# A change to a kernel

A Trainium2 kernel in Tile for eight cores. Each change is traced through the code before it is run; then its result is given, and at the end why.

## The reference

~~~python
import jax, jax.numpy as jnp
from jax import lax
import numpy as np
D_MODEL = 2048
BATCH = 1
SEQ = 256
DEPTH = 1
CHUNK = 64
N_LEFT_CHUNKS = 8
BAND = (N_LEFT_CHUNKS + 1) * CHUNK
ATT_WIDTH = D_MODEL // 2
ATT_HEADS = 8
ATT_HEAD_DIM = ATT_WIDTH // ATT_HEADS
MAX_REL = 128
REL_SIZE = 2 * MAX_REL + 1
GRN_WIDTH = D_MODEL - ATT_WIDTH
GRN_HEADS = 8
GRN_KEY_DIM = GRN_WIDTH // GRN_HEADS
GRN_VAL_DIM = GRN_WIDTH // GRN_HEADS
MIX_WIDTH = ATT_WIDTH + GRN_WIDTH
IN_COLS = 3 * ATT_WIDTH + 4 * GRN_WIDTH
D_FF = -(-8 * D_MODEL // (3 * 256)) * 256
EPS = 1e-6
kernel_name = "hybrid_chunk_attn_hgrn2_block"
def rmsnorm(x, gain):
    xf = x.astype(jnp.float32)
    y = xf * lax.rsqrt(jnp.mean(xf * xf, axis=-1, keepdims=True) + EPS)
    return (y * gain.astype(jnp.float32)).astype(x.dtype)
def chunk_band_attention(q, k, v, rel_bias):
    B, S, H, Dh = q.shape
    n_chunks = S // CHUNK
    qc = q.reshape(B, n_chunks, CHUNK, H, Dh)
    pad = ((0, 0), (N_LEFT_CHUNKS * CHUNK, 0), (0, 0), (0, 0))
    kp = jnp.pad(k, pad).reshape(B, n_chunks + N_LEFT_CHUNKS, CHUNK, H, Dh)
    vp = jnp.pad(v, pad).reshape(B, n_chunks + N_LEFT_CHUNKS, CHUNK, H, Dh)
    band_idx = jnp.arange(n_chunks)[:, None] + jnp.arange(N_LEFT_CHUNKS + 1)[None, :]
    kb = kp[:, band_idx].reshape(B, n_chunks, BAND, H, Dh)
    vb = vp[:, band_idx].reshape(B, n_chunks, BAND, H, Dh)
    scores = jnp.einsum('bcqhd,bckhd->bhcqk', qc, kb,
                        preferred_element_type=jnp.float32) * (Dh ** -0.5)
    dist = N_LEFT_CHUNKS * CHUNK + jnp.arange(CHUNK)[:, None] - jnp.arange(BAND)[None, :]
    rel_idx = jnp.clip(dist, -MAX_REL, MAX_REL) + MAX_REL
    bias = rel_bias.astype(jnp.float32)[:, rel_idx]
    scores = scores + bias[None, :, None]
    key_chunk = (jnp.arange(n_chunks)[:, None] - N_LEFT_CHUNKS
                 + jnp.arange(BAND)[None, :] // CHUNK)
    valid = key_chunk >= 0
    scores = jnp.where(valid[None, None, :, None, :], scores, jnp.finfo(jnp.float32).min)
    p = jax.nn.softmax(scores, axis=-1).astype(v.dtype)
    out = jnp.einsum('bhcqk,bckhd->bcqhd', p, vb)
    return out.reshape(B, S, H, Dh)
def hgrn2_mixer(q_raw, f_raw, i_val, g_raw, lb, gnorm_gain):
    B, S, _ = q_raw.shape
    n_chunks = S // CHUNK
    dtype = q_raw.dtype
    q = jax.nn.silu(q_raw.astype(jnp.float32))
    lbf = lb.astype(jnp.float32)
    f = lbf + (1.0 - lbf) * jax.nn.sigmoid(f_raw.astype(jnp.float32))
    k = 1.0 - f
    shp_k = (B, n_chunks, CHUNK, GRN_HEADS, GRN_KEY_DIM)
    q = q.reshape(shp_k)
    k = k.reshape(shp_k)
    b = jnp.cumsum(jnp.log(f).reshape(shp_k), axis=2)
    b_last = b[:, :, -1:]
    v = i_val.astype(jnp.float32).reshape(B, n_chunks, CHUNK, GRN_HEADS, GRN_VAL_DIM)
    q_dec = q * jnp.exp(b)
    a = jnp.einsum('bcthk,bcshk->bchts', q_dec, k * jnp.exp(-b))
    causal = jnp.tril(jnp.ones((CHUNK, CHUNK), dtype=bool))
    a = jnp.where(causal, a, 0.0)
    o_intra = jnp.einsum('bchts,bcshv->bcthv', a, v)
    u = jnp.einsum('bcshk,bcshv->bchkv', k * jnp.exp(b_last - b), v)
    decay = jnp.exp(b_last[:, :, 0])
    def step(state, inp):
        u_c, d_c = inp
        return d_c[..., None] * state + u_c, state
    s0 = jnp.zeros((B, GRN_HEADS, GRN_KEY_DIM, GRN_VAL_DIM), jnp.float32)
    _, s_start = lax.scan(step, s0, (jnp.swapaxes(u, 0, 1), jnp.swapaxes(decay, 0, 1)))
    s_start = jnp.swapaxes(s_start, 0, 1)
    o_inter = jnp.einsum('bcthk,bchkv->bcthv', q_dec, s_start)
    o = (o_intra + o_inter).reshape(B, S, GRN_HEADS, GRN_VAL_DIM)
    o = o * lax.rsqrt(jnp.mean(o * o, axis=-1, keepdims=True) + EPS) * gnorm_gain.astype(jnp.float32)
    o = o.reshape(B, S, GRN_HEADS * GRN_VAL_DIM) * jax.nn.silu(g_raw.astype(jnp.float32))
    return o.astype(dtype)
def setup_float32(seed: int = 0) -> dict:
    key = jax.random.key(0)
    ks = jax.random.split(key, 16)
    f32 = jnp.float32
    x = jax.random.normal(ks[0], (BATCH, SEQ, D_MODEL), f32)
    norm1_gain = 1.0 + 0.02 * jax.random.normal(ks[1], (DEPTH, D_MODEL), f32)
    w_in = jax.random.normal(ks[2], (DEPTH, D_MODEL, IN_COLS), f32) * D_MODEL ** -0.5
    rel_bias = 0.1 * jax.random.normal(ks[3], (DEPTH, ATT_HEADS, REL_SIZE), f32)
    lower_bounds = 0.1 * jax.random.normal(ks[4], (DEPTH + 1, GRN_WIDTH), f32)
    grn_norm_gain = 1.0 + 0.02 * jax.random.normal(ks[5], (DEPTH, GRN_VAL_DIM), f32)
    attn_out_gain = 1.0 + 0.02 * jax.random.normal(ks[6], (DEPTH, ATT_WIDTH), f32)
    w_out = jax.random.normal(ks[7], (DEPTH, MIX_WIDTH, D_MODEL), f32) * MIX_WIDTH ** -0.5
    norm2_gain = 1.0 + 0.02 * jax.random.normal(ks[8], (DEPTH, D_MODEL), f32)
    w_gate = jax.random.normal(ks[9], (DEPTH, D_MODEL, D_FF), f32) * D_MODEL ** -0.5
    w_up = jax.random.normal(ks[10], (DEPTH, D_MODEL, D_FF), f32) * D_MODEL ** -0.5
    w_down = jax.random.normal(ks[11], (DEPTH, D_FF, D_MODEL), f32) * D_FF ** -0.5
    final_gain = 1.0 + 0.02 * jax.random.normal(ks[12], (D_MODEL,), f32)
    return {"x": x, "norm1_gain": norm1_gain, "w_in": w_in, "rel_bias": rel_bias,
            "lower_bounds": lower_bounds, "grn_norm_gain": grn_norm_gain,
            "attn_out_gain": attn_out_gain, "w_out": w_out, "norm2_gain": norm2_gain,
            "w_gate": w_gate, "w_up": w_up, "w_down": w_down, "final_gain": final_gain}
def reference_float32(x, norm1_gain, w_in, rel_bias, lower_bounds, grn_norm_gain, attn_out_gain,
              w_out, norm2_gain, w_gate, w_up, w_down, final_gain):
    B, S, _ = x.shape
    lb_all = jnp.cumsum(jax.nn.softmax(lower_bounds.astype(jnp.float32), axis=0), axis=0)
    for l in range(DEPTH):
        h = rmsnorm(x, norm1_gain[l])
        proj = h @ w_in[l]
        o1 = ATT_WIDTH
        q_a = proj[..., 0:o1].reshape(B, S, ATT_HEADS, ATT_HEAD_DIM)
        k_a = proj[..., o1:2 * o1].reshape(B, S, ATT_HEADS, ATT_HEAD_DIM)
        v_a = proj[..., 2 * o1:3 * o1].reshape(B, S, ATT_HEADS, ATT_HEAD_DIM)
        base = 3 * ATT_WIDTH
        q_r = proj[..., base:base + GRN_WIDTH]
        f_r = proj[..., base + GRN_WIDTH:base + 2 * GRN_WIDTH]
        i_r = proj[..., base + 2 * GRN_WIDTH:base + 3 * GRN_WIDTH]
        g_r = proj[..., base + 3 * GRN_WIDTH:base + 4 * GRN_WIDTH]
        attn = chunk_band_attention(q_a, k_a, v_a, rel_bias[l]).reshape(B, S, ATT_WIDTH)
        attn = rmsnorm(attn, attn_out_gain[l])
        rec = hgrn2_mixer(q_r, f_r, i_r, g_r, lb_all[l], grn_norm_gain[l])
        mixed = jnp.concatenate([attn, rec.astype(attn.dtype)], axis=-1)
        x = x + (mixed @ w_out[l]).astype(x.dtype)
        h2 = rmsnorm(x, norm2_gain[l])
        ff = jax.nn.silu(h2 @ w_gate[l]) * (h2 @ w_up[l])
        x = x + (ff @ w_down[l]).astype(x.dtype)
    return rmsnorm(x, final_gain)
_drawn_inputs = setup_float32
def setup_float32(seed=0):
    import zlib
    import numpy as np
    out = dict(_drawn_inputs(seed))
    spreads = {}
    factors = {'lower_bounds': 8.0,
     'grn_norm_gain': 6.814,
     'attn_out_gain': 4.566,
     'norm2_gain': 4.718,
     'final_gain': 2.903}
    for name, (base, spread) in spreads.items():
        noise = np.random.default_rng([zlib.crc32(name.encode()), seed]).standard_normal(out[name].shape)
        drawn = base * np.exp(spread * noise) if base else spread * noise
        out[name] = __import__('jax').numpy.asarray(drawn.astype(out[name].dtype))
    for name, factor in factors.items():
        out[name] = (out[name] * factor).astype(out[name].dtype)
    return out
def setup_inputs():
    return {k: jnp.asarray(v).astype(jnp.bfloat16) for k, v in setup_float32(0).items()}
def reference(**inputs):
    out = reference_float32(**{k: v.astype(jnp.float32) for k, v in inputs.items()})
    return jax.tree.map(lambda v: v.astype(jnp.bfloat16), out)
~~~

## The kernel

This version passes the check below.

~~~python
import concourse.bass as bass
from concourse import mybir
BF = mybir.dt.bfloat16
F32 = mybir.dt.float32
U8 = mybir.dt.uint8
ACT = mybir.ActivationFunctionType
ALU = mybir.AluOpType
AXX = mybir.AxisListType.X
EPS = 1e-6
G8 = [list(range(8))]
A8 = ("core_a", "core_b", "hbm")
SCALE = 128 ** -0.5
def input_shard_spec():
    return {
        "rel_bias": (None, A8, None),
        "lower_bounds": (None, A8),
        "attn_out_gain": (None, A8),
        "w_out": (None, None, A8),
        "norm2_gain": (None, A8),
        "w_gate": (None, None, A8),
        "w_up": (None, None, A8),
        "w_down": (None, None, A8),
        "final_gain": (A8,),
    }
def kernel(tc, ins, outs):
    nc = tc.nc
    with tc.sbuf_pool(name="sb", bufs=1) as sb, tc.psum_pool(name="ps", bufs=8) as pp:
        _body(tc, nc, ins, outs, sb, pp)
def _body(tc, nc, ins, outs, sb, pp):
    def bank(dt=F32):
        return pp.tile([128, 512 if dt == F32 else 1024], dt, name="bank", tag="bank")
    def T(name, shape, dt=BF, tag=None):
        return sb.tile(shape, dt, name=name, **({"tag": tag} if tag else {}))
    V, A, P, PE, SP = nc.vector, nc.scalar, nc.gpsimd, nc.tensor, nc.sync
    A.preload_act_table_set("natural_log_exp_and_others")
    x = ins["x"][0]
    xs = T("xs", [128, 2, 2048])
    xsf = xs[:].rearrange("p h c -> p (h c)")
    xv = x.rearrange("(h p) c -> p h c", p=128)
    pid = SP.partition_id()
    par = pid % 2
    pr = pid // 2
    wv = ins["w_in"][0].rearrange("(k p) c -> p k c", p=128)
    winb = T("winb", [128, 3, 16, 256])
    win = [winb[:, r] for r in range(3)]
    wg_own = T("wgown", [128, 16, 128])
    tbase = [4096 - par * 1024, par * 1024, 5120 - par * 3072]
    qoff = [((pr + 3 - r) % 4) * 256 for r in range(3)]
    col = [SP.snap(tbase[r] + qoff[r]) for r in range(3)]
    gcol = SP.snap(pid * 128 + 6144)
    def load_win(r, k0, k1):
        SP.dma_start(out=win[r][:, k0:k1, :], in_=wv[:, k0:k1, bass.ds(col[r], 256)])
    for c in range(4):
        SP.dma_start(out=xs[:, :, c * 512:(c + 1) * 512], in_=xv[:, :, c * 512:(c + 1) * 512])
        load_win(0, 4 * c, 4 * c + 4)
    for r in (1, 2):
        for c in range(4):
            load_win(r, 4 * c, 4 * c + 4)
    xown_s = T("xown_s", [128, 2, 256])
    SP.dma_start(out=xown_s[:], in_=xv[:, :, bass.ds(SP.snap(pid * 256), 256)])
    for c in range(2):
        SP.dma_start(out=wg_own[:, 8 * c:8 * c + 8, :], in_=wv[:, 8 * c:8 * c + 8, bass.ds(gcol, 128)])
    wo = T("wo", [128, 16, 256])
    wov = ins["w_out"][0].rearrange("(k p) c -> p k c", p=128)
    for c in range(4):
        SP.dma_start(out=wo[:, 4 * c:4 * c + 4, :], in_=wov[:, 4 * c:4 * c + 4, :])
    wgu = T("wgu", [128, 16, 2, 704])
    gv = ins["w_gate"][0].rearrange("(k p) c -> p k c", p=128)
    uv = ins["w_up"][0].rearrange("(k p) c -> p k c", p=128)
    for c in range(8):
        SP.dma_start(out=wgu[:, 2 * c:2 * c + 2, 0, :], in_=gv[:, 2 * c:2 * c + 2, :])
        SP.dma_start(out=wgu[:, 2 * c:2 * c + 2, 1, :], in_=uv[:, 2 * c:2 * c + 2, :])
    wl = xsf[:, 0:2048].rearrange("p (k c) -> p k c", k=16)
    wd = winb[:].rearrange("p r k c -> p (r k c)").rearrange("p (r b c) -> p r b c", r=8, b=6)
    dv = ins["w_down"][0].rearrange("(r q) c -> r q c", q=704)
    g1 = T("g1", [128, 16])
    A.dma_start(out=g1[:], in_=ins["norm1_gain"][0].rearrange("(k p) -> p k", p=128))
    lbr = T("lbr", [128, 2])
    A.dma_start(out=lbr[:], in_=ins["lower_bounds"].rearrange("r p -> p r"))
    gn = T("gn", [128, 1])
    A.dma_start(out=gn[:], in_=ins["grn_norm_gain"].rearrange("o p -> p o"))
    ag = T("ag", [128, 1])
    A.dma_start(out=ag[:], in_=ins["attn_out_gain"].rearrange("o p -> p o"))
    g2 = T("g2", [128, 2])
    A.dma_start(out=g2[:], in_=ins["norm2_gain"][0].rearrange("(b p) -> p b", p=128))
    fg = T("fg", [128, 256])
    fgsrc = ins["final_gain"]
    A.dma_start(out=fg[:], in_=fgsrc[:].rearrange("(o c) -> o c", o=1).broadcast_to([128, 256]))
    rext = nc.dram_tensor("rext", [512], BF)
    rb = ins["rel_bias"][0]
    P.dma_start(out=rext[0:257].rearrange("(o c) -> o c", o=1), in_=rb[0:1, 0:257])
    P.dma_start(out=rext[257:512].rearrange("(c o) -> c o", o=1), in_=rb[0:1, 256:257].broadcast_to([255, 1]))
    hk = T("hk", [128, 2, 128])
    for b in range(2):
        src = rext[1 + 128 * b:1 + 128 * b + 128]
        hsrc = bass.AP(tensor=src.tensor, offset=src.offset, ap=[[1, 128], [1, 128]])
        P.dma_start(out=hk[:, b, :], in_=hsrc)
    identf = T("identf", [128, 128], F32)
    P.memset(identf[:], 0.0)
    P.affine_select(out=identf[:], in_=identf[:], compare_op=ALU.not_equal, fill=1.0, base=0,
                    pattern=[[-1, 128]], channel_multiplier=1)
    ident = T("ident", [128, 128])
    V.tensor_copy(ident[:], identf[:])
    anti = T("anti", [128, 128])
    P.memset(anti[:], 0.0)
    P.affine_select(out=anti[:], in_=anti[:], compare_op=ALU.not_equal, fill=128 ** 0.5, base=-127,
                    pattern=[[1, 128]], channel_multiplier=1)
    ones = T("ones", [128, 128])
    V.memset(ones[:], 1.0)
    ones8 = T("ones8", [8, 128], F32)
    V.memset(ones8[:], 1.0)
    mq = T("mq", [1, 128])
    V.memset(mq[:], 0.0)
    V.memset(mq[:, 0:64], 1.0)
    mk = T("mk", [1, 128])
    V.memset(mk[:], 0.0)
    V.memset(mk[:, 64:128], -1e30)
    cmf = T("cmf", [128, 128], F32)
    V.memset(cmf[:], 1.0)
    P.affine_select(out=cmf[:], in_=cmf[:], compare_op=ALU.is_ge, fill=0.0, base=0,
                    pattern=[[1, 128]], channel_multiplier=-1)
    cm = T("cm", [128, 128], U8)
    V.tensor_copy(cm[:], cmf[:])
    V.memset(cm[0:64, 64:128], 0)
    cmask = T("cmask", [128, 256], F32)
    V.memset(cmask[:], 1.0)
    for c in range(4):
        V.memset(cmask[:, 64 * c:64 * c + 1], 0.0)
    lbe = T("lbe", [128, 4], F32)
    V.tensor_tensor(lbe[:, 0:1], lbr[:, 1:2], lbr[:, 0:1], op=ALU.subtract)
    A.activation(lbe[:, 0:1], lbe[:, 0:1], ACT.Exp)
    V.tensor_scalar(lbe[:, 0:1], lbe[:, 0:1], 1.0, None, op0=ALU.add)
    V.reciprocal(lbe[:, 1:2], lbe[:, 0:1])
    V.tensor_scalar(lbe[:, 2:3], lbe[:, 1:2], -1.0, 1.0, op0=ALU.mult, op1=ALU.add)
    gnf = T("gnf", [128, 1], F32)
    V.tensor_copy(gnf[:], gn[:])
    agf = T("agf", [128, 1], F32)
    V.tensor_copy(agf[:], ag[:])
    epsb = T("epsb", [128, 1], F32)
    V.memset(epsb[:], EPS)
    def rsqrt_mean(out, in_, n, tmp):
        p = out.shape[0]
        A.activation(tmp, in_, ACT.Ln, bias=epsb[0:p, :], scale=1.0 / n)
        A.activation(out, tmp, ACT.Exp, scale=-0.5)
    xtb = T("xtb", [128, 2064], F32)
    xt = xtb[:, 0:2048].bitcast(BF).rearrange("p (k t) -> p k t", k=16)
    ss1 = T("ss1", [128, 2, 4], F32)
    junk = T("junk", [128, 512])
    for c in range(4):
        pt = bank(BF)
        ptv = pt[:].rearrange("p (k h t) -> p k h t", k=4, h=2)
        for k in range(4):
            for h in range(2):
                cc = (4 * c + k) * 128
                PE.transpose(ptv[:, k, h, :], xs[:, h, cc:cc + 128], ident[:])
        V.tensor_tensor(xt[:, 4 * c:4 * c + 4, :], pt[:].rearrange("p (k t) -> p k t", k=4),
                        g1[:, 4 * c:4 * c + 4].unsqueeze(2).broadcast_to([128, 4, 256]), op=ALU.mult)
        for h in range(2):
            A.activation(junk[:], xs[:, h, c * 512:(c + 1) * 512], ACT.Square, accum_out=ss1[:, h, c:c + 1])
    s1 = T("s1", [128, 2], F32)
    V.tensor_reduce(s1[:], ss1[:], axis=AXX, op=ALU.add)
    rs1 = T("rs1", [128, 2], F32)
    s1t = T("s1t", [128, 2], F32)
    rsqrt_mean(rs1[:], s1[:], 2048, s1t[:])
    rbp = bank()
    for h in range(2):
        PE.matmul(rbp[:, h * 128:(h + 1) * 128], lhsT=rs1[:, h:h + 1].broadcast_to([128, 128]),
                  rhs=identf[:], start=True, stop=True)
    rbc = T("rbc", [128, 256], F32)
    A.copy(rbc[:], rbp[:, 0:256])
    xo = T("xo", [128, 2, 2, 128], F32)
    vpid = V.partition_id()
    vpr = vpid // 2
    vq = [V.snap(((vpr + 3 - r) % 4) * 2) for r in range(3)]
    vp = [V.snap(((vpr + r + 1) % 4) * 2) for r in range(3)]
    sndb = T("sndb", [128, 3, 8, 256])
    rcvb = T("rcvb", [128, 3, 8, 256])
    snd = [sndb[:, r] for r in range(3)]
    rcv = [rcvb[:, r] for r in range(3)]
    loc = [T(f"loc{r}", [128, 2, 256]) for r in range(3)]
    for r in range(3):
        P.memset(snd[r], 0.0)
    mx = [T(f"mx{h}", [128, 2, 128]) for h in range(2)]
    mall = [T(f"mall{h}", [128, 8, 2, 128]) for h in range(2)]
    sa = [T(f"sa{h}", [1, 128], F32) for h in range(2)]
    saall = [T(f"saall{h}", [8, 128], F32) for h in range(2)]
    x2g = [T(f"x2g{h}", [128, 2, 128]) for h in range(2)]
    h2 = [T(f"h2{h}", [128, 8, 2, 128]) for h in range(2)]
    sx = [T(f"sx{h}", [1, 128], F32) for h in range(2)]
    sxall = [T(f"sxall{h}", [8, 128], F32) for h in range(2)]
    ff = [T(f"ff{h}", [128, 6, 128]) for h in range(2)]
    fall = [b[:].rearrange("p a b c -> p (a b c)")[:, 0:5120].rearrange("p (r b t) -> p r b t", r=8, b=5)
            for b in (sndb, rcvb)]
    fall5 = [wg_own[0:64, 8 * h:8 * h + 8, :] for h in range(2)]
    fin = [T(f"fin{h}", [128, 129], F32) for h in range(2)]
    finall = [xtb[:, 1032 * h:1032 * h + 1032].rearrange("p (r c) -> p r c", r=8) for h in range(2)]
    shared = [t[:] for t in [sndb, rcvb] + mall + saall + h2 + sxall + [wg_own, xtb]]
    with tc.collective(replica_groups=G8, shared_outs=shared, sems=17) as cc:
        sem = iter(cc.sems)
        def gather(dst, src, pattern="R p f -> S p R f", a2a=False):
            s = next(sem)
            kw = {"rearrange": pattern} if a2a else {"repeat": pattern}
            inc = cc.remote_dma_broadcast_einops(dst, src, remote_sem=s, **kw)
            cc.wait_inc(s, inc, acquire=[dst])
        for r in range(3):
            pj = bank()
            for b in range(2):
                for k in range(16):
                    PE.matmul(pj[:, b * 256:(b + 1) * 256], lhsT=win[r][:, k, b * 128:(b + 1) * 128],
                              rhs=xt[:, k, :], start=(k == 0), stop=(k == 15))
            V.tensor_tensor(snd[r][:, bass.ds(vq[r], 2), :], pj[:].rearrange("p (b t) -> p b t", b=2),
                            rbc[:].unsqueeze(1).broadcast_to([128, 2, 256]), op=ALU.mult)
            gather(rcv[r][:], snd[r][:], "R p S f -> S p R f", a2a=True)
        pxo = bank(BF)
        for h in range(2):
            for b in range(2):
                PE.transpose(pxo[:, (2 * h + b) * 128:(2 * h + b + 1) * 128],
                             xown_s[:, h, b * 128:(b + 1) * 128], ident[:])
        V.tensor_copy(xo[:].rearrange("p a b t -> p (a b t)"), pxo[:, 0:512])
        fq = T("fq", [128, 2, 256], F32)
        V.tensor_scalar(fq[:], rcv[0][:, bass.ds(vp[0], 2), :], -40.0, None, op0=ALU.max)
        def sigmoid(out, in_, tmp):
            A.activation(tmp, in_, ACT.Exp, scale=-1.0)
            A.activation(tmp, tmp, ACT.Ln, bias=1.0)
            A.activation(out, tmp, ACT.Exp, scale=-1.0)
        fs = T("fs", [128, 256], F32)
        tmp0 = T("tmp0", [128, 256], F32)
        sigmoid(fs[:], fq[:, 0, :], tmp0[:])
        ft = T("ft", [128, 256], F32)
        V.tensor_scalar(ft[:], fs[:], lbe[:, 2:3], lbe[:, 1:2], op0=ALU.mult, op1=ALU.add)
        kt = T("kt", [128, 256], F32)
        V.tensor_scalar(kt[:], ft[:], -1.0, 1.0, op0=ALU.mult, op1=ALU.add)
        lf = T("lf", [128, 256], F32)
        A.activation(lf[:], ft[:], ACT.Ln)
        bt = T("bt", [128, 256], F32)
        V.tensor_tensor_scan(bt[:], cmask[:], lf[:], 0.0, op0=ALU.mult, op1=ALU.add)
        qs = T("qs", [128, 256], F32)
        tmp1 = T("tmp1", [128, 256], F32)
        sigmoid(qs[:], fq[:, 1, :], tmp1[:])
        eb = T("eb", [128, 256], F32)
        A.activation(eb[:], bt[:], ACT.Exp)
        enb = T("enb", [128, 256], F32)
        A.activation(enb[:], bt[:], ACT.Exp, scale=-1.0)
        qf = T("qf", [128, 256], F32)
        V.tensor_tensor(qf[:], rcv[0][:, bass.ds(vp[0] + 1, 1), :].rearrange("p o t -> p (o t)"), qs[:], op=ALU.mult)
        qd = T("qd", [128, 256])
        V.tensor_tensor(qd[:], qf[:], eb[:], op=ALU.mult)
        kdf = T("kdf", [128, 256], F32)
        V.tensor_tensor(kdf[:], kt[:], enb[:], op=ALU.mult)
        kd = T("kd", [128, 256])
        A.copy(kd[:], kdf[:])
        kl = T("kl", [128, 256])
        ebl = eb[:].rearrange("p (c t) -> p c t", c=4)[:, :, 63:64]
        V.tensor_tensor(kl[:].rearrange("p (c t) -> p c t", c=4), kdf[:].rearrange("p (c t) -> p c t", c=4),
                        ebl.broadcast_to([128, 4, 64]), op=ALU.mult)
        klp = bank(BF)
        for h in range(2):
            PE.transpose(klp[:, h * 128:(h + 1) * 128], kl[:, h * 128:(h + 1) * 128], ident[:])
        klt = T("klt", [128, 2, 128])
        V.tensor_copy(klt[:].rearrange("p h k -> p (h k)"), klp[:, 0:256])
        at = T("at", [128, 2, 128])
        V.memset(at[:], 0.0)
        for h in range(2):
            ap_ = bank()
            PE.matmul(ap_[:, 0:128], lhsT=kd[:, h * 128:(h + 1) * 128], rhs=qd[:, h * 128:(h + 1) * 128],
                      start=True, stop=True)
            V.copy_predicated(at[:, h, :], cm[:], ap_[:, 0:128])
        V.tensor_copy(loc[1][:], rcv[1][:, bass.ds(vp[1], 2), :])
        qa, ka = loc[1][:, 0, :], loc[1][:, 1, :]
        pts = []
        for h in range(2):
            nk = 128 * (h + 1)
            sc = bank()
            for kb in range(h + 1):
                o = sc[:, kb * 128:(kb + 1) * 128]
                PE.matmul(o, lhsT=qa[:, h * 128:(h + 1) * 128], rhs=ka[:, kb * 128:(kb + 1) * 128],
                          start=True, stop=False)
                PE.matmul(o, lhsT=hk[:, h - kb, :], rhs=anti[:], start=False, stop=(kb != h))
                if kb == h:
                    PE.matmul(o, lhsT=mq[:], rhs=mk[:], start=False, stop=True)
            nm = T(f"nm{h}", [128, 1], F32)
            V.tensor_reduce(nm[:], sc[:, 0:nk], axis=AXX, op=ALU.max, negate=True)
            V.tensor_scalar(nm[:], nm[:], SCALE, None, op0=ALU.mult)
            pe_ = T(f"pe{h}", [128, nk], F32)
            rsum = T(f"rsum{h}", [128, 1], F32)
            A.activation(pe_[:], sc[:, 0:nk], ACT.Exp, bias=nm[:], scale=SCALE, accum_out=rsum[:])
            rinv = T(f"rinv{h}", [128, 1], F32)
            V.reciprocal(rinv[:], rsum[:])
            pb = T(f"pb{h}", [128, nk])
            V.tensor_scalar(pb[:], pe_[:], rinv[:], None, op0=ALU.mult)
            ptp = bank(BF)
            for kb in range(h + 1):
                PE.transpose(ptp[:, kb * 128:(kb + 1) * 128], pb[:, kb * 128:(kb + 1) * 128], ident[:])
            pt_ = T(f"pt{h}", [128, nk])
            A.copy(pt_[:], ptp[:, 0:nk])
            pts.append(pt_)
        gp = bank()
        for k in range(16):
            PE.matmul(gp[:, 0:256], lhsT=wg_own[:, k, :], rhs=xt[:, k, :], start=(k == 0), stop=(k == 15))
        gr = T("gr", [128, 256], F32)
        V.tensor_tensor(gr[:], gp[:, 0:256], rbc[:], op=ALU.mult)
        gc = T("gc", [128, 256], F32)
        V.tensor_scalar(gc[:], gr[:], -40.0, None, op0=ALU.max)
        gsg = T("gsg", [128, 256], F32)
        tmp2 = T("tmp2", [128, 256], F32)
        sigmoid(gsg[:], gc[:], tmp2[:])
        sg = T("sg", [128, 256], F32)
        V.scalar_tensor_tensor(sg[:], in0=gr[:], scalar=gnf[:], in1=gsg[:], op0=ALU.mult, op1=ALU.mult)
        for r in range(8):
            SP.dma_start(out=wd[:, r, 0:5, :], in_=dv[r, 0:640, :].rearrange("(b p) c -> p b c", p=128))
        SP.dma_start(out=wd[0:64, :, 5, :], in_=dv[:, 640:704, :].rearrange("r p c -> p r c"))
        V.tensor_copy(loc[2][:], rcv[2][:, bass.ds(vp[2], 2), :])
        vtp = bank(BF)
        for i in range(2):
            for h in range(2):
                PE.transpose(vtp[:, (2 * i + h) * 128:(2 * i + h + 1) * 128],
                             loc[2][:, i, h * 128:(h + 1) * 128], ident[:])
        vt = T("vt", [128, 2, 2, 128])
        V.tensor_copy(vt[:].rearrange("p a b c -> p (a b c)"), vtp[:, 0:512])
        vi, va = vt[:, 0], vt[:, 1]
        sts = [None]
        stf = None
        for c in range(3):
            up = bank()
            lo = 64 * (c % 2)
            PE.matmul(up[:, 0:128], lhsT=klt[lo:lo + 64, c // 2, :], rhs=vi[lo:lo + 64, c // 2, :],
                      start=True, stop=True)
            sb_ = T(f"stb{c}", [128, 128])
            if c == 0:
                nstf = T(f"stf{c}", [128, 128], F32)
                V.tensor_copy(nstf[:], up[:, 0:128])
            else:
                nstf = T(f"stf{c}", [128, 128], F32)
                V.scalar_tensor_tensor(nstf[:], in0=stf[:], scalar=eb[:, 64 * c + 63:64 * c + 64],
                                       in1=up[:, 0:128], op0=ALU.mult, op1=ALU.add)
            A.copy(sb_[:], nstf[:])
            stf = nstf
            sts.append(sb_)
        for h in range(2):
            oa = bank()
            for kb in range(h + 1):
                PE.matmul(oa[:, 0:128], lhsT=va[:, kb, :], rhs=pts[h][:, kb * 128:(kb + 1) * 128],
                          start=(kb == 0), stop=(kb == h))
            A.activation(mx[h][:, 0, :], oa[:, 0:128], ACT.Copy, scale=agf[:])
            sqa = T(f"sqa{h}", [128, 128])
            A.activation(sqa[:], oa[:, 0:128], ACT.Square)
            og = bank()
            PE.matmul(og[:, 0:128], lhsT=vi[:, h, :], rhs=at[:, h, :], start=True, stop=False)
            if h == 0:
                PE.matmul(og[:, 64:128], lhsT=sts[1][:], rhs=qd[:, 64:128], start=False, stop=True)
            else:
                PE.matmul(og[:, 0:64], lhsT=sts[2][:], rhs=qd[:, 128:192], start=False, stop=False)
                PE.matmul(og[:, 64:128], lhsT=sts[3][:], rhs=qd[:, 192:256], start=False, stop=True)
            sqo = T(f"sqo{h}", [128, 128])
            A.activation(sqo[:], og[:, 0:128], ACT.Square)
            sso = bank()
            PE.matmul(sso[:, 0:128], lhsT=ones[:], rhs=sqo[:], start=True, stop=True)
            osg = T(f"osg{h}", [128, 128], F32)
            V.tensor_tensor(osg[:], og[:, 0:128], sg[:, h * 128:(h + 1) * 128], op=ALU.mult)
            rso = T(f"rso{h}", [128, 128], F32)
            rst = T(f"rst{h}", [128, 128], F32)
            rsqrt_mean(rso[:], sso[:, 0:128], 128, rst[:])
            V.tensor_tensor(mx[h][:, 1, :], osg[:], rso[:], op=ALU.mult)
            gather(mall[h][:].rearrange("p r a t -> p r (a t)"), mx[h][:].rearrange("p a t -> p (a t)"))
            ssa = bank()
            PE.matmul(ssa[0:1, 0:128], lhsT=ones[:, 0:1], rhs=sqa[:], start=True, stop=True)
            V.tensor_copy(sa[h][:], ssa[0:1, 0:128])
            gather(saall[h][:], sa[h][:], "R p f -> S (R p) f")
        x2b = []
        for h in range(2):
            yo = bank()
            yv = yo[:].rearrange("p (s b t) -> p s b t", s=2, b=2)
            for s in (1, 0):
                for b in range(2):
                    for r in range(8):
                        PE.matmul(yv[:, s, b, :], lhsT=wo[:, 8 * s + r, b * 128:(b + 1) * 128],
                                  rhs=mall[h][:, r, s, :], start=(r == 0), stop=(r == 7))
            rp = bank()
            PE.matmul(rp[:, 0:128], lhsT=ones8[:], rhs=saall[h][:], start=True, stop=True)
            ra = T(f"ra{h}", [128, 128], F32)
            rat = T(f"rat{h}", [128, 128], F32)
            rsqrt_mean(ra[:], rp[:, 0:128], 1024, rat[:])
            rr = T(f"rr{h}", [128, 2, 128], F32, tag="rr")
            V.tensor_tensor(rr[:], yv[:, 1], xo[:, h], op=ALU.add)
            ta = T(f"ta{h}", [128, 2, 128], F32, tag="ta")
            V.tensor_tensor(ta[:], yv[:, 0], ra[:].unsqueeze(1).broadcast_to([128, 2, 128]), op=ALU.mult)
            x2 = T(f"x2{h}", [128, 2, 128])
            V.tensor_tensor(x2[:], ta[:], rr[:], op=ALU.add)
            V.tensor_tensor(x2g[h][:], x2[:], g2[:].unsqueeze(2).broadcast_to([128, 2, 128]), op=ALU.mult)
            gather(h2[h][:].rearrange("p r a t -> p r (a t)"), x2g[h][:].rearrange("p a t -> p (a t)"))
            sqx = T(f"sqx{h}", [128, 2, 128])
            A.activation(sqx[:], x2[:], ACT.Square)
            ssx = bank()
            for b in range(2):
                PE.matmul(ssx[0:1, 0:128], lhsT=ones[:, 0:1], rhs=sqx[:, b, :], start=(b == 0), stop=(b == 1))
            V.tensor_copy(sx[h][:], ssx[0:1, 0:128])
            gather(sxall[h][:], sx[h][:], "R p f -> S (R p) f")
            x2b.append(x2)
        r2s = []
        for h in range(2):
            rp = bank()
            PE.matmul(rp[:, 0:128], lhsT=ones8[:], rhs=sxall[h][:], start=True, stop=True)
            r2 = T(f"r2{h}", [128, 128], F32)
            r2t = T(f"r2t{h}", [128, 128], F32)
            rsqrt_mean(r2[:], rp[:, 0:128], 2048, r2t[:])
            r2s.append(r2)
        for h in range(2):
            r2 = r2s[h]
            bk = [bank(), bank(), bank()]
            def blk(i):
                return bk[i // 4][:, (i % 4) * 128:(i % 4 + 1) * 128]
            if h == 0:
                for c in range(8):
                    V.tensor_copy(wl[:, 2 * c:2 * c + 2, :].rearrange("p k (s f) -> p k s f", s=2),
                                  wgu[:, 2 * c:2 * c + 2, :, 640:704])
            for k in range(16):
                rhs = h2[h][:, k // 2, k % 2, :]
                lw = [wgu[:, k, 0, 128 * i:128 * i + 128] for i in range(4)]
                lw += [wgu[:, k, 1, 128 * i:128 * i + 128] for i in range(4)]
                lw += [wgu[:, k, 0, 512:640], wgu[:, k, 1, 512:640], wl[:, k, :]]
                for i in range(11):
                    PE.matmul(blk(i), lhsT=lw[i], rhs=rhs, start=(k == 0 and i % 4 == 0), stop=(k == 15), skip_group_check=True)
            for part, (n, gsl, usl, np_, f0) in enumerate((
                    (4, bk[0][:, 0:512], bk[1][:, 0:512], 128, 0),
                    (1, blk(8), blk(9), 128, 4),
                    (1, bk[2][0:64, 256:384], bk[2][64:128, 256:384], 64, 5))):
                rb_ = r2[0:np_, :].unsqueeze(1).broadcast_to([np_, n, 128])
                gs = xsf[0:np_, 2048:2048 + 256 * n].bitcast(F32).rearrange("p (n t) -> p n t", n=n)
                V.tensor_tensor(gs, gsl.rearrange("p (n t) -> p n t", n=n), rb_, op=ALU.mult)
                sl = T(f"sl{h}{part}", [np_, n, 128], F32, tag=f"sl{part}")
                A.activation(sl[:], gs, ACT.Silu)
                us = xsf[0:np_, 3072:3072 + 256 * n].bitcast(F32).rearrange("p (n t) -> p n t", n=n)
                V.tensor_tensor(us, usl.rearrange("p (n t) -> p n t", n=n), rb_, op=ALU.mult)
                V.tensor_tensor(ff[h][0:np_, f0:f0 + n, :], us, sl[:], op=ALU.mult)
            gather(fall[h][:].rearrange("p r a t -> p r (a t)"), ff[h][:, 0:5, :].rearrange("p a t -> p (a t)"))
            gather(fall5[h][:], ff[h][0:64, 5, :])
        for h in range(2):
            yd = bank()
            o = yd[:, 0:256]
            for b in range(2):
                PE.matmul(yd[:, b * 128:(b + 1) * 128], lhsT=x2b[h][:, b, :], rhs=ident[:], start=(b == 0), stop=False,
                          skip_group_check=True)
            for r in range(8):
                for b in range(5):
                    PE.matmul(o, lhsT=fall[h][:, r, b, :], rhs=wd[:, r, b, :], start=False, stop=False,
                              skip_group_check=True)
            for r in range(8):
                PE.matmul(o, lhsT=fall5[h][:, r, :], rhs=wd[0:64, r, 5, :], start=False, stop=(r == 7),
                          skip_group_check=True)
            jk = T(f"jk{h}", [128, 256], F32, tag="jk")
            A.activation(jk[:], o, ACT.Square, accum_out=fin[h][:, 128:129])
            V.tensor_tensor(fin[h][:, 0:128].bitcast(BF), o, fg[:], op=ALU.mult)
            gather(finall[h][:], fin[h][:])
            sf = T(f"sf{h}", [128, 1], F32)
            V.tensor_reduce(sf[:], finall[h][:, :, 128:129].rearrange("p r o -> p (r o)"),
                            axis=AXX, op=ALU.add)
            rf = T(f"rf{h}", [128, 1], F32)
            rft = T(f"rft{h}", [128, 1], F32)
            rsqrt_mean(rf[:], sf[:], 2048, rft[:])
            yo_ = xs[:, h, :].rearrange("p (r c) -> p r c", r=8)
            V.tensor_scalar(yo_, finall[h][:, :, 0:128].bitcast(BF), rf[:], None, op0=ALU.mult)
            SP.dma_start(out=outs[0][0, h * 128:(h + 1) * 128, :], in_=xs[:, h, :])
~~~

## The check

Each version is built for the chip and then run in the instruction-level simulator with its race detector on. The run must end, and the outputs must be finite and agree with the reference within bounds. A version can fail by a data race, a semaphore race, a deadlock, NaN or inf, wrong values, a read of memory that it has not written, or a refusal by the build. The simulator fills memory that was never written with NaN and refuses most reads of bytes that still belong to an earlier tile. Tile gives a tile its slot at its first write; tiles of one tag take their slots in the order in which the code first writes them, while other ready work may be reordered; a deadlock over slots is found when the kernel is built.

## Change 1, to the kernel above

~~~diff
--- before.py
+++ after.py
@@ -48,33 +48,43 @@
     qoff = [((pr + 3 - r) % 4) * 256 for r in range(3)]
     col = [SP.snap(tbase[r] + qoff[r]) for r in range(3)]
     gcol = SP.snap(pid * 128 + 6144)
-    def load_win(r, k0, k1):
-        SP.dma_start(out=win[r][:, k0:k1, :], in_=wv[:, k0:k1, bass.ds(col[r], 256)])
+    inflight = []
+    def load(out, in_, depth=4, after=()):
+        ins_ = SP.dma_start(out=out, in_=in_).ins
+        deps = list(after)
+        if len(inflight) >= depth:
+            deps.append(inflight[-depth])
+        for d in deps:
+            tc.add_manual_dep(ins_, d.name, mybir.DependencyInfo(mybir.DependencyClass.Sync,
+                                                                 mybir.DependencyReason.DATA), reason="load pacing")
+        inflight.append(ins_)
+        return ins_
+    def load_win(r, k0, k1, **kw):
+        load(win[r][:, k0:k1, :], wv[:, k0:k1, bass.ds(col[r], 256)], **kw)
     for c in range(4):
-        SP.dma_start(out=xs[:, :, c * 512:(c + 1) * 512], in_=xv[:, :, c * 512:(c + 1) * 512])
-        load_win(0, 4 * c, 4 * c + 4)
-    for r in (1, 2):
+        load(xs[:, :, c * 512:(c + 1) * 512], xv[:, :, c * 512:(c + 1) * 512], depth=8)
+    for r in range(3):
         for c in range(4):
             load_win(r, 4 * c, 4 * c + 4)
     xown_s = T("xown_s", [128, 2, 256])
-    SP.dma_start(out=xown_s[:], in_=xv[:, :, bass.ds(SP.snap(pid * 256), 256)])
-    for c in range(2):
-        SP.dma_start(out=wg_own[:, 8 * c:8 * c + 8, :], in_=wv[:, 8 * c:8 * c + 8, bass.ds(gcol, 128)])
+    load(xown_s[:], xv[:, :, bass.ds(SP.snap(pid * 256), 256)])
+    for c in range(4):
+        load(wg_own[:, 4 * c:4 * c + 4, :], wv[:, 4 * c:4 * c + 4, bass.ds(gcol, 128)])
     wo = T("wo", [128, 16, 256])
     wov = ins["w_out"][0].rearrange("(k p) c -> p k c", p=128)
-    for c in range(4):
-        SP.dma_start(out=wo[:, 4 * c:4 * c + 4, :], in_=wov[:, 4 * c:4 * c + 4, :])
+    for c in (2, 3, 0, 1):
+        load(wo[:, 4 * c:4 * c + 4, :], wov[:, 4 * c:4 * c + 4, :])
     wgu = T("wgu", [128, 16, 2, 704])
     gv = ins["w_gate"][0].rearrange("(k p) c -> p k c", p=128)
     uv = ins["w_up"][0].rearrange("(k p) c -> p k c", p=128)
     for c in range(8):
-        SP.dma_start(out=wgu[:, 2 * c:2 * c + 2, 0, :], in_=gv[:, 2 * c:2 * c + 2, :])
-        SP.dma_start(out=wgu[:, 2 * c:2 * c + 2, 1, :], in_=uv[:, 2 * c:2 * c + 2, :])
+        load(wgu[:, 2 * c:2 * c + 2, 0, :], gv[:, 2 * c:2 * c + 2, :])
+        load(wgu[:, 2 * c:2 * c + 2, 1, :], uv[:, 2 * c:2 * c + 2, :])
     wl = xsf[:, 0:2048].rearrange("p (k c) -> p k c", k=16)
     wd = winb[:].rearrange("p r k c -> p (r k c)").rearrange("p (r b c) -> p r b c", r=8, b=6)
     dv = ins["w_down"][0].rearrange("(r q) c -> r q c", q=704)
-    g1 = T("g1", [128, 16])
-    A.dma_start(out=g1[:], in_=ins["norm1_gain"][0].rearrange("(k p) -> p k", p=128))
+    g1r = T("g1r", [16, 128])
+    A.dma_start(out=g1r[:], in_=ins["norm1_gain"][0].rearrange("(k p) -> k p", p=128))
     lbr = T("lbr", [128, 2])
     A.dma_start(out=lbr[:], in_=ins["lower_bounds"].rearrange("r p -> p r"))
     gn = T("gn", [128, 1])
@@ -142,10 +152,13 @@
         p = out.shape[0]
         A.activation(tmp, in_, ACT.Ln, bias=epsb[0:p, :], scale=1.0 / n)
         A.activation(out, tmp, ACT.Exp, scale=-0.5)
-    xtb = T("xtb", [128, 2064], F32)
-    xt = xtb[:, 0:2048].bitcast(BF).rearrange("p (k t) -> p k t", k=16)
+    xt = T("xt", [128, 16, 256])
+    g1p = bank(BF)
+    PE.transpose(g1p[:, 0:16], g1r[:], ident[0:16, 0:16])
+    g1 = T("g1", [128, 16], F32)
+    V.tensor_copy(g1[:], g1p[:, 0:16])
     ss1 = T("ss1", [128, 2, 4], F32)
-    junk = T("junk", [128, 512])
+    junk = wgu[:, 15, 1, 0:512]
     for c in range(4):
         pt = bank(BF)
         ptv = pt[:].rearrange("p (k h t) -> p k h t", k=4, h=2)
@@ -156,30 +169,24 @@
         V.tensor_tensor(xt[:, 4 * c:4 * c + 4, :], pt[:].rearrange("p (k t) -> p k t", k=4),
                         g1[:, 4 * c:4 * c + 4].unsqueeze(2).broadcast_to([128, 4, 256]), op=ALU.mult)
         for h in range(2):
-            A.activation(junk[:], xs[:, h, c * 512:(c + 1) * 512], ACT.Square, accum_out=ss1[:, h, c:c + 1])
+            A.activation(junk, xs[:, h, c * 512:(c + 1) * 512], ACT.Square, accum_out=ss1[:, h, c:c + 1])
     s1 = T("s1", [128, 2], F32)
     V.tensor_reduce(s1[:], ss1[:], axis=AXX, op=ALU.add)
     rs1 = T("rs1", [128, 2], F32)
     s1t = T("s1t", [128, 2], F32)
     rsqrt_mean(rs1[:], s1[:], 2048, s1t[:])
-    rbp = bank()
-    for h in range(2):
-        PE.matmul(rbp[:, h * 128:(h + 1) * 128], lhsT=rs1[:, h:h + 1].broadcast_to([128, 128]),
-                  rhs=identf[:], start=True, stop=True)
-    rbc = T("rbc", [128, 256], F32)
-    A.copy(rbc[:], rbp[:, 0:256])
     xo = T("xo", [128, 2, 2, 128], F32)
     vpid = V.partition_id()
     vpr = vpid // 2
     vq = [V.snap(((vpr + 3 - r) % 4) * 2) for r in range(3)]
     vp = [V.snap(((vpr + r + 1) % 4) * 2) for r in range(3)]
     sndb = T("sndb", [128, 3, 8, 256])
-    rcvb = T("rcvb", [128, 3, 8, 256])
+    rcvb = T("rcvb", [128, 3072], F32)
     snd = [sndb[:, r] for r in range(3)]
-    rcv = [rcvb[:, r] for r in range(3)]
+    rcv = [rcvb[:, 1024 * r:1024 * r + 1024].bitcast(BF).rearrange("p (s t) -> p s t", s=8) for r in range(3)]
     loc = [T(f"loc{r}", [128, 2, 256]) for r in range(3)]
     for r in range(3):
-        P.memset(snd[r], 0.0)
+        (V, P, P)[r].memset(snd[r].rearrange("p s t -> p (s t)").bitcast(F32), 0.0)
     mx = [T(f"mx{h}", [128, 2, 128]) for h in range(2)]
     mall = [T(f"mall{h}", [128, 8, 2, 128]) for h in range(2)]
     sa = [T(f"sa{h}", [1, 128], F32) for h in range(2)]
@@ -188,13 +195,16 @@
     h2 = [T(f"h2{h}", [128, 8, 2, 128]) for h in range(2)]
     sx = [T(f"sx{h}", [1, 128], F32) for h in range(2)]
     sxall = [T(f"sxall{h}", [8, 128], F32) for h in range(2)]
-    ff = [T(f"ff{h}", [128, 6, 128]) for h in range(2)]
-    fall = [b[:].rearrange("p a b c -> p (a b c)")[:, 0:5120].rearrange("p (r b t) -> p r b t", r=8, b=5)
-            for b in (sndb, rcvb)]
-    fall5 = [wg_own[0:64, 8 * h:8 * h + 8, :] for h in range(2)]
+    sndf = sndb[:].rearrange("p r s t -> p (r s t)")
+    ff = [sndf[:, 768 * h:768 * h + 768].rearrange("p (n t) -> p n t", n=6) for h in range(2)]
+    gsb, slb, usb = [sndf[:, 1536 * i:1536 * i + 1536].bitcast(F32).rearrange("p (n t) -> p n t", n=6)
+                     for i in (1, 2, 3)]
+    fall = [T(f"fall{h}", [128, 8, 5, 128]) for h in range(2)]
+    fall5 = [mall[0][0:64, 4 * h:4 * h + 4].rearrange("p r s t -> p (r s t)").rearrange("p (r t) -> p r t", r=8)
+             for h in range(2)]
     fin = [T(f"fin{h}", [128, 129], F32) for h in range(2)]
-    finall = [xtb[:, 1032 * h:1032 * h + 1032].rearrange("p (r c) -> p r c", r=8) for h in range(2)]
-    shared = [t[:] for t in [sndb, rcvb] + mall + saall + h2 + sxall + [wg_own, xtb]]
+    finall = [rcvb[:, 1032 * h:1032 * h + 1032].rearrange("p (r c) -> p r c", r=8) for h in range(2)]
+    shared = [t[:] for t in [rcvb] + mall + saall + h2 + sxall + fall]
     with tc.collective(replica_groups=G8, shared_outs=shared, sems=17) as cc:
         sem = iter(cc.sems)
         def gather(dst, src, pattern="R p f -> S p R f", a2a=False):
@@ -208,9 +218,16 @@
                 for k in range(16):
                     PE.matmul(pj[:, b * 256:(b + 1) * 256], lhsT=win[r][:, k, b * 128:(b + 1) * 128],
                               rhs=xt[:, k, :], start=(k == 0), stop=(k == 15))
+            if r == 0:
+                rbp = bank()
+                for h in range(2):
+                    PE.matmul(rbp[:, h * 128:(h + 1) * 128], lhsT=rs1[:, h:h + 1].broadcast_to([128, 128]),
+                              rhs=identf[:], start=True, stop=True)
+                rbc = T("rbc", [128, 256], F32)
+                A.copy(rbc[:], rbp[:, 0:256])
             V.tensor_tensor(snd[r][:, bass.ds(vq[r], 2), :], pj[:].rearrange("p (b t) -> p b t", b=2),
                             rbc[:].unsqueeze(1).broadcast_to([128, 2, 256]), op=ALU.mult)
-            gather(rcv[r][:], snd[r][:], "R p S f -> S p R f", a2a=True)
+            gather(rcv[r], snd[r], "R p S f -> S p R f", a2a=True)
         pxo = bank(BF)
         for h in range(2):
             for b in range(2):
@@ -219,39 +236,37 @@
         V.tensor_copy(xo[:].rearrange("p a b t -> p (a b t)"), pxo[:, 0:512])
         fq = T("fq", [128, 2, 256], F32)
         V.tensor_scalar(fq[:], rcv[0][:, bass.ds(vp[0], 2), :], -40.0, None, op0=ALU.max)
-        def sigmoid(out, in_, tmp):
-            A.activation(tmp, in_, ACT.Exp, scale=-1.0)
-            A.activation(tmp, tmp, ACT.Ln, bias=1.0)
-            A.activation(out, tmp, ACT.Exp, scale=-1.0)
-        fs = T("fs", [128, 256], F32)
-        tmp0 = T("tmp0", [128, 256], F32)
-        sigmoid(fs[:], fq[:, 0, :], tmp0[:])
-        ft = T("ft", [128, 256], F32)
-        V.tensor_scalar(ft[:], fs[:], lbe[:, 2:3], lbe[:, 1:2], op0=ALU.mult, op1=ALU.add)
-        kt = T("kt", [128, 256], F32)
-        V.tensor_scalar(kt[:], ft[:], -1.0, 1.0, op0=ALU.mult, op1=ALU.add)
-        lf = T("lf", [128, 256], F32)
-        A.activation(lf[:], ft[:], ACT.Ln)
+        def sigmoid(out, in_):
+            A.activation(out, in_, ACT.Exp, scale=-1.0)
+            A.activation(out, out, ACT.Ln, bias=1.0)
+            A.activation(out, out, ACT.Exp, scale=-1.0)
+        fs = xsf[:, 0:512].bitcast(F32)
+        sigmoid(fs, fq[:, 0, :])
+        ft = xsf[:, 512:1024].bitcast(F32)
+        V.tensor_scalar(ft, fs, lbe[:, 2:3], lbe[:, 1:2], op0=ALU.mult, op1=ALU.add)
+        kt = xsf[:, 1024:1536].bitcast(F32)
+        V.tensor_scalar(kt, ft, -1.0, 1.0, op0=ALU.mult, op1=ALU.add)
+        lf = xsf[:, 1536:2048].bitcast(F32)
+        A.activation(lf, ft, ACT.Ln)
         bt = T("bt", [128, 256], F32)
-        V.tensor_tensor_scan(bt[:], cmask[:], lf[:], 0.0, op0=ALU.mult, op1=ALU.add)
-        qs = T("qs", [128, 256], F32)
-        tmp1 = T("tmp1", [128, 256], F32)
-        sigmoid(qs[:], fq[:, 1, :], tmp1[:])
+        V.tensor_tensor_scan(bt[:], cmask[:], lf, 0.0, op0=ALU.mult, op1=ALU.add)
+        qs = xsf[:, 2048:2560].bitcast(F32)
+        sigmoid(qs, fq[:, 1, :])
         eb = T("eb", [128, 256], F32)
         A.activation(eb[:], bt[:], ACT.Exp)
-        enb = T("enb", [128, 256], F32)
-        A.activation(enb[:], bt[:], ACT.Exp, scale=-1.0)
-        qf = T("qf", [128, 256], F32)
-        V.tensor_tensor(qf[:], rcv[0][:, bass.ds(vp[0] + 1, 1), :].rearrange("p o t -> p (o t)"), qs[:], op=ALU.mult)
+        enb = xsf[:, 2560:3072].bitcast(F32)
+        A.activation(enb, bt[:], ACT.Exp, scale=-1.0)
+        qf = xsf[:, 3072:3584].bitcast(F32)
+        V.tensor_tensor(qf, rcv[0][:, bass.ds(vp[0] + 1, 1), :].rearrange("p o t -> p (o t)"), qs, op=ALU.mult)
         qd = T("qd", [128, 256])
-        V.tensor_tensor(qd[:], qf[:], eb[:], op=ALU.mult)
-        kdf = T("kdf", [128, 256], F32)
-        V.tensor_tensor(kdf[:], kt[:], enb[:], op=ALU.mult)
+        V.tensor_tensor(qd[:], qf, eb[:], op=ALU.mult)
+        kdf = xsf[:, 3584:4096].bitcast(F32)
+        V.tensor_tensor(kdf, kt, enb, op=ALU.mult)
         kd = T("kd", [128, 256])
-        A.copy(kd[:], kdf[:])
+        A.copy(kd[:], kdf)
         kl = T("kl", [128, 256])
         ebl = eb[:].rearrange("p (c t) -> p c t", c=4)[:, :, 63:64]
-        V.tensor_tensor(kl[:].rearrange("p (c t) -> p c t", c=4), kdf[:].rearrange("p (c t) -> p c t", c=4),
+        V.tensor_tensor(kl[:].rearrange("p (c t) -> p c t", c=4), kdf.rearrange("p (c t) -> p c t", c=4),
                         ebl.broadcast_to([128, 4, 64]), op=ALU.mult)
         klp = bank(BF)
         for h in range(2):
@@ -267,7 +282,7 @@
             V.copy_predicated(at[:, h, :], cm[:], ap_[:, 0:128])
         V.tensor_copy(loc[1][:], rcv[1][:, bass.ds(vp[1], 2), :])
         qa, ka = loc[1][:, 0, :], loc[1][:, 1, :]
-        pts = []
+        pts, pbs = [], []
         for h in range(2):
             nk = 128 * (h + 1)
             sc = bank()
@@ -288,12 +303,7 @@
             V.reciprocal(rinv[:], rsum[:])
             pb = T(f"pb{h}", [128, nk])
             V.tensor_scalar(pb[:], pe_[:], rinv[:], None, op0=ALU.mult)
-            ptp = bank(BF)
-            for kb in range(h + 1):
-                PE.transpose(ptp[:, kb * 128:(kb + 1) * 128], pb[:, kb * 128:(kb + 1) * 128], ident[:])
-            pt_ = T(f"pt{h}", [128, nk])
-            A.copy(pt_[:], ptp[:, 0:nk])
-            pts.append(pt_)
+            pbs.append(pb)
         gp = bank()
         for k in range(16):
             PE.matmul(gp[:, 0:256], lhsT=wg_own[:, k, :], rhs=xt[:, k, :], start=(k == 0), stop=(k == 15))
@@ -302,13 +312,21 @@
         gc = T("gc", [128, 256], F32)
         V.tensor_scalar(gc[:], gr[:], -40.0, None, op0=ALU.max)
         gsg = T("gsg", [128, 256], F32)
-        tmp2 = T("tmp2", [128, 256], F32)
-        sigmoid(gsg[:], gc[:], tmp2[:])
+        sigmoid(gsg[:], gc[:])
         sg = T("sg", [128, 256], F32)
         V.scalar_tensor_tensor(sg[:], in0=gr[:], scalar=gnf[:], in1=gsg[:], op0=ALU.mult, op1=ALU.mult)
         for r in range(8):
-            SP.dma_start(out=wd[:, r, 0:5, :], in_=dv[r, 0:640, :].rearrange("(b p) c -> p b c", p=128))
-        SP.dma_start(out=wd[0:64, :, 5, :], in_=dv[:, 640:704, :].rearrange("r p c -> p r c"))
+            load(wd[:, r, 0:5, :], dv[r, 0:640, :].rearrange("(b p) c -> p b c", p=128))
+        load(wd[0:64, :, 5, :], dv[:, 640:704, :].rearrange("r p c -> p r c"))
+        for h in range(2):
+            pb = pbs[h]
+            nk = 128 * (h + 1)
+            ptp = bank(BF)
+            for kb in range(h + 1):
+                PE.transpose(ptp[:, kb * 128:(kb + 1) * 128], pb[:, kb * 128:(kb + 1) * 128], ident[:])
+            pt_ = T(f"pt{h}", [128, nk])
+            A.copy(pt_[:], ptp[:, 0:nk])
+            pts.append(pt_)
         V.tensor_copy(loc[2][:], rcv[2][:, bass.ds(vp[2], 2), :])
         vtp = bank(BF)
         for i in range(2):
@@ -425,15 +443,13 @@
                     (1, blk(8), blk(9), 128, 4),
                     (1, bk[2][0:64, 256:384], bk[2][64:128, 256:384], 64, 5))):
                 rb_ = r2[0:np_, :].unsqueeze(1).broadcast_to([np_, n, 128])
-                gs = xsf[0:np_, 2048:2048 + 256 * n].bitcast(F32).rearrange("p (n t) -> p n t", n=n)
+                gs, sl, us = [t_[0:np_, f0:f0 + n, :] for t_ in (gsb, slb, usb)]
                 V.tensor_tensor(gs, gsl.rearrange("p (n t) -> p n t", n=n), rb_, op=ALU.mult)
-                sl = T(f"sl{h}{part}", [np_, n, 128], F32, tag=f"sl{part}")
-                A.activation(sl[:], gs, ACT.Silu)
-                us = xsf[0:np_, 3072:3072 + 256 * n].bitcast(F32).rearrange("p (n t) -> p n t", n=n)
+                A.activation(sl, gs, ACT.Silu)
                 V.tensor_tensor(us, usl.rearrange("p (n t) -> p n t", n=n), rb_, op=ALU.mult)
-                V.tensor_tensor(ff[h][0:np_, f0:f0 + n, :], us, sl[:], op=ALU.mult)
+                V.tensor_tensor(ff[h][0:np_, f0:f0 + n, :], us, sl, op=ALU.mult)
             gather(fall[h][:].rearrange("p r a t -> p r (a t)"), ff[h][:, 0:5, :].rearrange("p a t -> p (a t)"))
-            gather(fall5[h][:], ff[h][0:64, 5, :])
+            gather(fall5[h], ff[h][0:64, 5, :])
         for h in range(2):
             yd = bank()
             o = yd[:, 0:256]
@@ -450,7 +466,7 @@
             jk = T(f"jk{h}", [128, 256], F32, tag="jk")
             A.activation(jk[:], o, ACT.Square, accum_out=fin[h][:, 128:129])
             V.tensor_tensor(fin[h][:, 0:128].bitcast(BF), o, fg[:], op=ALU.mult)
-            gather(finall[h][:], fin[h][:])
+            gather(finall[h], fin[h][:])
             sf = T(f"sf{h}", [128, 1], F32)
             V.tensor_reduce(sf[:], finall[h][:, :, 128:129].rearrange("p r o -> p (r o)"),
                             axis=AXX, op=ALU.add)
~~~

### Trace

1. Diff in order.
- Loads: SP DMAs now go through `load`, which adds a manual Sync dependency on the load `depth` places earlier. Chunk order changes for win, wg_own and wo; destinations stay the same.
- g1: loaded as rows `g1r` [16,128], transposed through a bank into an F32 `g1`.
- `xtb` becomes `xt` alone. `junk` becomes `wgu[:, 15, 1, 0:512]`.
- `rbp`/`rbc` move after the first projection's matmuls.
- `rcvb` becomes [128,3072] F32; the `snd` memsets are F32 and split over V and P.
- `ff`, `gsb`, `slb`, `usb` live in sndb; `fall` gets own tiles; `fall5` lies in mall[0]; `finall` lies in rcvb; the `shared` list changes.
- Gate temporaries lie in xsf; `sigmoid` works in place.
- The transposes of `pb` move after the g projection.
- The SwiGLU temporaries use the sndb views.

2. Pacing. Load n waits on load n-4, or n-8 for the first four. At load 0 the list is empty; at load 4 (win, c=0) the dependency is load 0; the last wd load waits on the load four before it. Could this close a cycle? Each edge points to an earlier load on the same queue. The wd loads also wait for the PE reads of winb, and the loads that those need are issued before. No cycle forms.

3. g1. `PE.transpose(g1p[:, 0:16], g1r[:], ident[0:16, 0:16])` takes [16,128] bf16 to [128,16] bf16 in a BF bank, an even unit-step run. `ident` is written earlier by V, and g1r by its DMA. The multiply then takes one PSUM input and one SBUF input, which is legal for VectorE as the Trainium skill's PSUM page states (at most one tensor input from PSUM).

4. `junk`. The squares are `A.activation(junk, xs[...], ACT.Square, accum_out=...)`, 8 calls (c 0..3, h 0..1), each writing 512 bf16 per partition to wgu row k=15, up half, columns 0:512. Who else writes those bytes? `load(wgu[:, 2 * c:2 * c + 2, 1, :], uv[...])` at c=7 covers k=14..15, columns 0:704. Which comes first in the code? The load loop stands just after `wgu = T(...)`, before g1r, before the constants and before the squares.
So the order Tile records is the DMA first, then the eight ACT writes, as a write after a write on one tile; ACT waits for the last w_up load and then overwrites it. Is there a later reload? After the squares the only new loads are wd's, into winb. No `load` of wgu follows.

5. Who reads the bytes? In the feed-forward at k=15, `lw += [wgu[:, k, 1, 128 * i:128 * i + 128] for i in range(4)]` reads columns 0:512 of the up half, exactly the overwritten range. The content left is the last call's (c=3, h=1): squares of x[128+p, 1536:2048]. These have mean near 1, against w_up entries near 2048^-0.5 = 0.022. So 128 of 2048 contraction rows, for 512 of each core's 704 up columns, carry values some fifty times too large. With normalised activations times norm2_gain near 4.7, those rows alone give up-values with a spread near sqrt(128) * 1.7 * 4.7, about 90, where about 4.7 is right. The feed-forward term is then dominated by garbage. Everything is finite, and the final normalisation keeps it so; it cannot restore direction. This is a failure on every schedule that keeps the code's dependencies.

6. Do other changes fail earlier? SBUF space, bytes per partition: loads (xs 8192, winb 24576, wgown 4096, xown 1024, wo 8192, wgu 45056) 91136; constants with fg and hk 4992; xt 8192; rbc and xo 3072; sndb and rcvb 24576; loc 3072; mx, mall, sa, saall, x2g, h2, sx, sxall 22528; fall 20480; fin 1032. That is 179080. Gate tiles fq to at 6656, pe/pb/pt 3072, gr to sg 4096, vt 1024, states 2304, sqa to rst 4096, ra/rat/rr/ta 4096, x2/sqx 2048, r2/r2t 2048, jk 1024: 209544. The small vectors add about 1 KiB, giving roughly 210600 against about 208 KiB. It fits, narrowly.

7. Remote writes onto reused bytes. `fall5` lands in mall[0]: could a peer write while this core's `yv` matmuls still read it? A peer sends fall5 only after h2[h] arrives from all cores, and this core's x2g[0] follows those matmuls through `rr` and `ta`. Both 4h:4h+4 slices hold 4*2*128 = 1024 = 8*128. `finall` ends at 2064 of 3072 columns in rcvb; the rcv reads feed mx, which every peer's later sends need. Both are ordered by data flow.

8. sndb views: ff 0:1536, gsb 1536:3072, slb 3072:4608, usb 4608:6144; 6144 = 3*8*256, without overlap. Local writes there come after h2 has arrived, which needs every peer to have received this core's a2a data. The xsf views take eight disjoint 512-column pieces ending at 4096; their previous readers, the transposes and squares, precede in the code, and wl overwrites 0:2048 only after fs, ft, kt and lf are used.

9. Semaphores: 3 a2a + 4 + 4 + 4 + 2 = 17, equal to `sems=17`. The `rbp` bank is written after pj's matmuls at r=0 and before V reads rbc, so neither blocks the other with eight slots.

10. Weighing: the only fault found is certain: ACT scratch lands on w_up rows already loaded and later used. Nothing traced stops the build or the run before the outputs are compared. The forecast is finite but wrong outputs.

Verdict before the run: it gives wrong values (chance of passing: 3 in 100).

### Result

The version gave wrong values.

~~~text
AssertionError: relative error 1.370511e+00 > 2e-2
assert 1.3705108830971247 < 0.02
~~~

## Trying a fix

Steps 4 and 5 found this fault: the relative error 1.370511e+00 against the bound 2e-2 fits squares left in `wgu[:, 15, 1, 0:512]`. The scratch needs bytes that nobody reads; a PSUM bank supplies them and keeps the change's saving of SBUF.

~~~diff
--- before.py
+++ after.py
@@ -159,5 +159,6 @@
     V.tensor_copy(g1[:], g1p[:, 0:16])
     ss1 = T("ss1", [128, 2, 4], F32)
-    junk = wgu[:, 15, 1, 0:512]
+    junkb = bank()
+    junk = junkb[:]
     for c in range(4):
         pt = bank(BF)
~~~

The w_up rows now stay as loaded, and the eight squares write 512 F32 elements, exactly one bank, with a dtype that ScalarE may write to PSUM. SBUF use is unchanged. One more of the eight bank slots is held until the last square, while g1p, four pt banks, pj and rbp use at most the other seven, so no slot cycle forms. The remaining risk is a second fault behind the wrong values, in the reused remote destinations. Chance of passing: 85 in 100.

The patched version passed the check.

The patched version passes, so the relative error came from the scratch rows; it was not run on a chip. The patch cures the fault and keeps the SBUF saving. It gives up one PSUM bank slot while the squares run. `xo`, which `pxo` fills later, would be another place for the scratch. The pacing and the other reused bytes passed together with it; no run tested them alone.

## Why change 1 failed

The deciding rule comes from the code and Tile's tracking: program order fixes the last writer, and ordering does not make the contents right. The load of the row stands before the squares, so the squares win, and nothing reloads it. Before the change the separate tile `T("junk", [128, 512])` kept the scratch away from every weight. A chip would be harmed too, since the instructions overwrite the weights there as well (not run).

The trace in hindsight. In step 1, "Chunk order changes" does not fit wg_own, whose load is only cut into four chunks instead of two, in the same order. In step 2, the first four loads wait on no earlier load, since the list is still shorter than 8. Steps 4 and 5 decided the verdict. The recount agrees: sqrt(128) * 1.7 * 4.7 is about 90, the tiles listed in step 6 come to 209544 bytes, and step 9 counts 17 gathers. The result shows that the build accepts the failing version and that its run reaches the comparison. The patched version moves only the scratch, into a PSUM bank, and passes, so the pacing and the `fall5`, `finall` and sndb reuses of steps 2, 7 and 8 hold in the simulator; that settles nothing about a chip.

To carry over. When a change moves scratch output into part of an existing tile, find the last write of data to those bytes, by a load or by an instruction, and the next read that needs the data; scratch written between the two replaces the data, and Tile's ordering makes that certain rather than preventing it.
